# Decode-token columns of both mixers: moved from a DRAM round trip to selection matmuls, with buffer re-homing and retimed mixer threads

A Trainium2 kernel in Tile, reviewed for correctness before it was run.

## The reference

~~~python
import jax, jax.numpy as jnp
from jax import lax
import numpy as np
D_MODEL = 2048
BATCH = 1
SEQ = 256
DEPTH = 1
DEC_BATCH = 8
DEC_SEQ = 1
PAST_LEN = 2048
PAGE_SIZE = 128
N_META = 16
H_RET = 8
DK_RET = D_MODEL // H_RET
DV_RET = D_MODEL // H_RET
DK_HG = 128
H_HG = D_MODEL // DK_HG
DV_HG = D_MODEL // H_HG
D_FF = ((8 * D_MODEL // 3 + 127) // 128) * 128
CHUNK_RET = 128
CHUNK_HG = 64
N_PROJ = 10
ALPHA = (2 * DEPTH) ** 0.25
BETA = (8 * DEPTH) ** -0.25
LN_EPS = 1e-5
ROPE_BASE = 10000.0
kernel_name = "hybrid_retention_hgrn2_macaron_step"
def layer_norm(x, g, b):
    xf = x.astype(jnp.float32)
    mu = jnp.mean(xf, axis=-1, keepdims=True)
    var = jnp.mean(jnp.square(xf - mu), axis=-1, keepdims=True)
    return ((xf - mu) * lax.rsqrt(var + LN_EPS)).astype(x.dtype) * g + b
def head_layer_norm(o):
    of = o.astype(jnp.float32)
    mu = jnp.mean(of, axis=-1, keepdims=True)
    var = jnp.mean(jnp.square(of - mu), axis=-1, keepdims=True)
    return ((of - mu) * lax.rsqrt(var + LN_EPS)).astype(o.dtype)
def head_rms_norm(o, g):
    of = o.astype(jnp.float32)
    ms = jnp.mean(jnp.square(of), axis=-1, keepdims=True)
    return (of * lax.rsqrt(ms + LN_EPS)).astype(o.dtype) * g
def swiglu(x, w_gate, w_up, w_down):
    return (jax.nn.silu(x @ w_gate) * (x @ w_up)) @ w_down
def rotary(x, pos):
    d = x.shape[-1]
    inv = ROPE_BASE ** (-jnp.arange(0, d, 2, dtype=jnp.float32) / d)
    ang = pos.astype(jnp.float32)[:, None] * inv[None, :]
    cos = jnp.cos(ang)[None, :, None, :].astype(x.dtype)
    sin = jnp.sin(ang)[None, :, None, :].astype(x.dtype)
    x1, x2 = x[..., 0::2], x[..., 1::2]
    return jnp.stack([x1 * cos - x2 * sin, x1 * sin + x2 * cos], axis=-1).reshape(x.shape)
def retention_log_decay():
    return jnp.log(1.0 - 2.0 ** (-5.0 - jnp.arange(H_RET, dtype=jnp.float32)))
def retention_chunk(S, q, k, v):
    C = q.shape[2]
    lg = retention_log_decay()
    idx = jnp.arange(C, dtype=jnp.float32)
    rel = idx[:, None] - idx[None, :]
    D = jnp.where(rel >= 0, jnp.exp(lg[:, None, None] * jnp.maximum(rel, 0.0)), 0.0).astype(q.dtype)
    inner = jnp.einsum('bhid,bhjd->bhij', q, k) * D
    q_dec = q * jnp.exp(lg[:, None] * (idx + 1.0))[:, :, None].astype(q.dtype)
    o = jnp.einsum('bhij,bhjv->bhiv', inner, v) + jnp.einsum('bhid,bhdv->bhiv', q_dec, S)
    k_dec = k * jnp.exp(lg[:, None] * (C - 1.0 - idx))[:, :, None].astype(k.dtype)
    S_new = jnp.exp(lg * C)[:, None, None].astype(S.dtype) * S + jnp.einsum('bhjd,bhjv->bhdv', k_dec, v)
    return S_new.astype(S.dtype), o
def hgrn2_chunk(S, q, k, v, logf):
    C = q.shape[2]
    b = jnp.cumsum(logf.astype(jnp.float32), axis=2)
    causal = jnp.tril(jnp.ones((C, C), dtype=bool))
    diff = b[:, :, :, None, :] - b[:, :, None, :, :]
    decay = jnp.exp(jnp.where(causal[None, None, :, :, None], diff, -jnp.inf)).astype(q.dtype)
    A = jnp.einsum('bhid,bhjd,bhijd->bhij', q, k, decay)
    o = jnp.einsum('bhij,bhjv->bhiv', A, v) + jnp.einsum('bhid,bhdv->bhiv', q * jnp.exp(b).astype(q.dtype), S)
    b_last = b[:, :, -1:, :]
    k_dec = k * jnp.exp(b_last - b).astype(k.dtype)
    S_new = jnp.exp(b_last[:, :, 0, :, None]) * S + jnp.einsum('bhjd,bhjv->bhdv', k_dec, v)
    return S_new.astype(S.dtype), o
def chunked_scan(chunk_fn, S0, seqs, chunk):
    S, o_meta = chunk_fn(S0, *[a[:, :, :N_META] for a in seqs])
    rest = [a[:, :, N_META:] for a in seqs]
    n = rest[0].shape[2] // chunk
    def to_chunks(a):
        B, H, L, d = a.shape
        return jnp.moveaxis(a.reshape(B, H, n, chunk, d), 2, 0)
    def step(carry, xs):
        return chunk_fn(carry, *xs)
    S, o_rest = lax.scan(step, S, tuple(to_chunks(a) for a in rest))
    B, H = o_rest.shape[1], o_rest.shape[2]
    o_rest = jnp.moveaxis(o_rest, 0, 2).reshape(B, H, n * chunk, o_rest.shape[-1])
    return S, jnp.concatenate([o_meta, o_rest], axis=2)
def token_mixer(x, pos, s_ret, s_hg, prompt, w_in, lb, hg_norm_g, w_out):
    B, L, _ = x.shape
    q_r, k_r, v_r, g_r, q_h, f_h, i_h, g_h, a_r, a_h = jnp.split(x @ w_in, N_PROJ, axis=-1)
    def to_heads(a, h):
        return jnp.swapaxes(a.reshape(B, L, h, -1), 1, 2)
    q_r = jnp.swapaxes(rotary(q_r.reshape(B, L, H_RET, DK_RET), pos), 1, 2)
    k_r = jnp.swapaxes(rotary(k_r.reshape(B, L, H_RET, DK_RET), pos), 1, 2) * (DK_RET ** -0.5)
    v_r = to_heads(v_r, H_RET)
    f = lb + (1.0 - lb) * jax.nn.sigmoid(f_h.astype(jnp.float32))
    logf = to_heads(jnp.log(f), H_HG)
    k_h = to_heads((1.0 - f).astype(x.dtype), H_HG)
    q_h = to_heads(jax.nn.silu(q_h), H_HG)
    i_h = to_heads(i_h, H_HG)
    if prompt:
        s_ret, o_r = chunked_scan(retention_chunk, s_ret, (q_r, k_r, v_r), CHUNK_RET)
        s_hg, o_h = chunked_scan(hgrn2_chunk, s_hg, (q_h, k_h, i_h, logf), CHUNK_HG)
    else:
        s_ret, o_r = retention_chunk(s_ret, q_r, k_r, v_r)
        s_hg, o_h = hgrn2_chunk(s_hg, q_h, k_h, i_h, logf)
    o_r = head_layer_norm(jnp.swapaxes(o_r, 1, 2)).reshape(B, L, D_MODEL) * jax.nn.silu(g_r)
    o_h = head_rms_norm(jnp.swapaxes(o_h, 1, 2), hg_norm_g.reshape(H_HG, DV_HG)).reshape(B, L, D_MODEL) * jax.nn.silu(g_h)
    y = jax.nn.sigmoid(a_r) * o_r + jax.nn.sigmoid(a_h) * o_h
    return y @ w_out, s_ret, s_hg
def decoder_layer(x, pos, s_ret, s_hg, prompt, ln1_g, ln1_b, f1_g, f1_u, f1_d, w_in, lb, hg_norm_g,
                  w_out, ln2_g, ln2_b, f2_g, f2_u, f2_d, ln3_g, ln3_b):
    x = layer_norm(ALPHA * x + 0.5 * swiglu(x, f1_g, f1_u, f1_d), ln1_g, ln1_b)
    m, s_ret, s_hg = token_mixer(x, pos, s_ret, s_hg, prompt, w_in, lb, hg_norm_g, w_out)
    x = layer_norm(ALPHA * x + m, ln2_g, ln2_b)
    x = layer_norm(ALPHA * x + 0.5 * swiglu(x, f2_g, f2_u, f2_d), ln3_g, ln3_b)
    return x, s_ret, s_hg
def setup_inputs(seed: int = 0) -> dict:
    key = jax.random.key(seed)
    ks = jax.random.split(key, 21)
    f32 = jnp.float32
    sD = D_MODEL ** -0.5
    sF = D_FF ** -0.5
    def nrm(k, shape, scale):
        return jax.random.normal(k, shape, f32) * scale
    return {
        "x_prompt": nrm(ks[0], (BATCH, SEQ, D_MODEL), 1.0),
        "x_sample": nrm(ks[1], (DEC_BATCH, DEC_SEQ, D_MODEL), 1.0),
        "state_ret": nrm(ks[2], (DEPTH, DEC_BATCH, H_RET, DK_RET, DV_RET), 0.5),
        "state_hgrn": nrm(ks[3], (DEPTH, DEC_BATCH, H_HG, DK_HG, DV_HG), 0.5),
        "meta_tokens": nrm(ks[4], (N_META, D_MODEL), 1.0),
        "ln1_g": 1.0 + nrm(ks[5], (DEPTH, D_MODEL), 0.02),
        "ln1_b": nrm(ks[6], (DEPTH, D_MODEL), 0.02),
        "ffn1_w_gate": nrm(ks[7], (DEPTH, D_MODEL, D_FF), sD),
        "ffn1_w_up": nrm(ks[8], (DEPTH, D_MODEL, D_FF), sD),
        "ffn1_w_down": nrm(ks[9], (DEPTH, D_FF, D_MODEL), sF * BETA),
        "w_in": nrm(ks[10], (DEPTH, D_MODEL, N_PROJ * D_MODEL), sD),
        "hgrn_lb_logits": nrm(ks[11], (DEPTH + 1, D_MODEL), 0.1),
        "hgrn_norm_g": 1.0 + nrm(ks[12], (DEPTH, D_MODEL), 0.02),
        "w_out": nrm(ks[13], (DEPTH, D_MODEL, D_MODEL), sD * BETA),
        "ln2_g": 1.0 + nrm(ks[14], (DEPTH, D_MODEL), 0.02),
        "ln2_b": nrm(ks[15], (DEPTH, D_MODEL), 0.02),
        "ffn2_w_gate": nrm(ks[16], (DEPTH, D_MODEL, D_FF), sD),
        "ffn2_w_up": nrm(ks[17], (DEPTH, D_MODEL, D_FF), sD),
        "ffn2_w_down": nrm(ks[18], (DEPTH, D_FF, D_MODEL), sF * BETA),
        "ln3_g": 1.0 + nrm(ks[19], (DEPTH, D_MODEL), 0.02),
        "ln3_b": nrm(ks[20], (DEPTH, D_MODEL), 0.02),
    }
def reference(x_prompt, x_sample, state_ret, state_hgrn, meta_tokens, ln1_g, ln1_b, ffn1_w_gate,
              ffn1_w_up, ffn1_w_down, w_in, hgrn_lb_logits, hgrn_norm_g, w_out, ln2_g, ln2_b,
              ffn2_w_gate, ffn2_w_up, ffn2_w_down, ln3_g, ln3_b):
    B = x_prompt.shape[0]
    dt = x_prompt.dtype
    lb_all = jnp.cumsum(jax.nn.softmax(hgrn_lb_logits.astype(jnp.float32), axis=0), axis=0)
    meta = jnp.broadcast_to(meta_tokens.astype(dt)[None], (B, N_META, D_MODEL))
    hp = jnp.concatenate([meta, x_prompt], axis=1)
    hs = x_sample
    pos_p = jnp.arange(N_META + SEQ, dtype=jnp.int32)
    pos_s = PAST_LEN + jnp.arange(DEC_SEQ, dtype=jnp.int32)
    rp_list, rs_list, gp_list, gs_list = [], [], [], []
    for l in range(DEPTH):
        lp = (ln1_g[l], ln1_b[l], ffn1_w_gate[l], ffn1_w_up[l], ffn1_w_down[l], w_in[l], lb_all[l],
              hgrn_norm_g[l], w_out[l], ln2_g[l], ln2_b[l], ffn2_w_gate[l], ffn2_w_up[l],
              ffn2_w_down[l], ln3_g[l], ln3_b[l])
        s_ret0 = jnp.zeros((B, H_RET, DK_RET, DV_RET), dt)
        s_hg0 = jnp.zeros((B, H_HG, DK_HG, DV_HG), dt)
        hp, rp, gp = decoder_layer(hp, pos_p, s_ret0, s_hg0, True, *lp)
        hs, rs, gs = decoder_layer(hs, pos_s, state_ret[l], state_hgrn[l], False, *lp)
        rp_list.append(rp)
        rs_list.append(rs)
        gp_list.append(gp)
        gs_list.append(gs)
    y_prompt = hp[:, N_META:]
    y_sample = hs
    state_ret_prompt = jnp.stack(rp_list, axis=0)
    state_ret_sample = jnp.stack(rs_list, axis=0)
    state_hgrn_prompt = jnp.stack(gp_list, axis=0)
    state_hgrn_sample = jnp.stack(gs_list, axis=0)
    return (y_prompt, y_sample, state_ret_prompt, state_ret_sample, state_hgrn_prompt, state_hgrn_sample)
_drawn_inputs = setup_inputs
def setup_inputs(seed=0):
    import zlib
    import numpy as np
    out = dict(_drawn_inputs(seed))
    spreads = {}
    factors = {'hgrn_norm_g': 8.0, 'ln2_g': 2.744, 'ln2_b': 2.709, 'ln3_g': 2.912, 'ln3_b': 2.871}
    for name, (base, spread) in spreads.items():
        noise = np.random.default_rng([zlib.crc32(name.encode()), seed]).standard_normal(out[name].shape)
        drawn = base * np.exp(spread * noise) if base else spread * noise
        out[name] = __import__('jax').numpy.asarray(drawn.astype(out[name].dtype))
    for name, factor in factors.items():
        out[name] = (out[name] * factor).astype(out[name].dtype)
    return out
~~~

## The kernel before

This version gave wrong values:

~~~text
output 0 (1, 256, 2048): relative error 1.563e-06 (under 2e-2 is asked for); farthest at (0, 216, 1531): -6.49170446395874 for -6.4917311668396
output 1 (8, 1, 2048): relative error 1.154e-01 (under 2e-2 is asked for); farthest at (2, 0, 920): 1.6387853622436523 for 3.160907506942749
output 2 (1, 1, 8, 256, 256): relative error 1.212e-06 (under 2e-2 is asked for); farthest at (0, 0, 7, 105, 236): -0.7772853970527649 for -0.7772796750068665
output 3 (1, 8, 8, 256, 256): relative error 9.142e-08 (under 2e-2 is asked for); farthest at (0, 0, 5, 249, 250): -1.152719497680664 for -1.1527202129364014
output 4 (1, 1, 16, 128, 128): relative error 1.259e-06 (under 2e-2 is asked for); farthest at (0, 0, 9, 36, 66): 0.9632904529571533 for 0.9632965922355652
output 5 (1, 8, 16, 128, 128): relative error 5.097e-07 (under 2e-2 is asked for); farthest at (0, 4, 0, 121, 31): 0.9191958904266357 for 0.9192036390304565
~~~

Parts that the change does not touch are left out, as marked.

~~~python
import math
from contextlib import ExitStack
import numpy as np
import concourse.bass as bass
import concourse.tile as tile
from concourse import mybir
from concourse._compat import with_exitstack
F32 = mybir.dt.float32
F32R = mybir.dt.float32r
U8 = mybir.dt.uint8
AF = mybir.ActivationFunctionType
ALU = mybir.AluOpType
PSUM = bass.MemoryType.PSUM
DRAM = bass.MemoryType.DRAM
P = 128
D = 2048
KC = D // P
DFF = 5504
FC = DFF // P
NMETA, SEQ, NS = 16, 256, 8
LP = NMETA + SEQ
T = LP + NS
TL = T - NMETA
PAST = 2048
HR, HG = 8, 16
ALPHA = 2.0 ** 0.25
EPS = 1e-5
U = 8
WT = U * P + 64
XT = 576
Y_SPACED = 0
PARTS = (0, 32, 64)
XL = {T: 296, T + 2: 284, TL: 288, TL + 2: 288}
HL = {T: 296, TL: 288}
SG = {T: 296, TL: TL}
WARM = 7
PE_CENTRED = 11
KSC = 1.0 / 16.0
LEVELS = (1, 2, 4, 8, 16, 32, 64)
MASKED = 5
MASKS = {1: [0], 2: [1, MASKED], 4: [2], 8: [3], 16: [4]}
W_LEVEL = 6
SCORES = ((0, 0, SEQ, P), (SEQ, P - NMETA, 2 * P - P + NMETA, P), (2 * SEQ - P + NMETA, SEQ - NMETA, NMETA, LP - 2 * P))
NSC = SCORES[2][0] + SCORES[2][2]
GAMMA = [1.0 - 2.0 ** (-5.0 - h) for h in range(HR)]
# ... lines 46 to 55 left out
QKV_ORDER = ["f", "q_h", "i_h", "q_r", "k_r", "v_r"]
LIVE = {"q_r", "q_h", "g_r", "g_h", "a_r", "a_h"}
PART = {"q_r": 0, "k_r": 1, "v_r": 2, "g_r": 3, "q_h": 4, "f": 5, "i_h": 6, "g_h": 7, "a_r": 8, "a_h": 9}
# ... lines 59 to 74 left out
def in_places():
    shift = []
    for g in in_groups():
        shift += [4 if len(g) == 2 and g[0][0] in LIVE else 0] * (KC * len(g) // U)
    return shift
def block_order(groups, nk):
    return [(k, m) for g in groups for k in range(nk) for m in g]
@with_exitstack
def trunk(ctx: ExitStack, tc: tile.TileContext, A, O):
    nc = tc.nc
    cst = ctx.enter_context(tc.tile_pool(name="cst", bufs=1))
    xp = ctx.enter_context(tc.tile_pool(name="xp", bufs=1))
    rp = ctx.enter_context(tc.tile_pool(name="rp", bufs=1))
    wp = ctx.enter_context(tc.tile_pool(name="wp", bufs=3))
    ps_a = ctx.enter_context(tc.tile_pool(name="ps_a", bufs=4, space=PSUM))
    ps_m = ctx.enter_context(tc.tile_pool(name="ps_m", bufs=4, space=PSUM))
    drp = ctx.enter_context(tc.tile_pool(name="drp", bufs=2, space=DRAM))
    ctx.enter_context(tc.manual_schedule(engines={mybir.EngineType.PE}))
    def acc_bank(name):
        return ps_a.tile([P, 512], F32, tag="acc", name=name)
    def mx_bank(name):
        return ps_m.tile([P, 512], F32, tag="mx", name=name)
    ident = cst.tile([P, P], F32, tag="ident", name="ident")
    ones = cst.tile([P, P], F32, tag="ones", name="ones")
    ones_r = cst.tile([P, P], F32R, tag="ones_r", name="ones_r")
    eps_l = cst.tile([P, 1], F32, tag="eps_l", name="eps_l")
    eps_h = cst.tile([P, 1], F32, tag="eps_h", name="eps_h")
    lnp = cst.tile([P, 6, KC], F32, tag="lnp", name="lnp")
    lbt = cst.tile([P, 2, KC], F32, tag="lbt", name="lbt")
    ngt = cst.tile([P, KC], F32, tag="ngt", name="ngt")
    lb = cst.tile([P, KC], F32, tag="lb", name="lb")
    olb = cst.tile([P, KC], F32, tag="olb", name="olb")
    dec = cst.tile([P, 3, HR], F32, tag="dec", name="dec")
    sel = cst.tile([P, NS], F32, tag="sel", name="sel")
    msk = cst.tile([P, MASKED + 1, 2 * P], U8, tag="msk", name="msk")
    lnb = cst.tile([P, 2, 2, KC], F32R, tag="lnb", name="lnb")
    nc.vector.memset(ones, 1.0)
    nc.scalar.copy(ones_r, ones)
    nc.vector.memset(eps_l, 4.0 * EPS)
    nc.vector.memset(eps_h, EPS)
    def turn(n):
        return tc.high_priority(offset=tc.tile_snap_priority() + 100 * (9 - n))
    def stream(w_dram, at_once=False, places=None):
        n_units = w_dram.shape[0]
        state = {"u": -1, "j": U, "hi": None, "lo": None}
        def load(u, parts=((0, U, tc.high_priority),)):
            raw = wp.tile([P, U, P], F32, tag="raw", name=f"raw{u}", bufs=3)
            at = places[u] if places else 0
            hi, lo = (
                wp.tile([P, WT], F32R, tag=tag, name=f"{tag}{u}")[:, at : at + U * P].rearrange("p (b c) -> p b c", b=U)
                for tag in ("whi", "wlo"))
            src = w_dram[u].rearrange("p (b c) -> p b c", b=U)
            for j0, j1, when in parts:
                with when():
                    nc.sync.dma_start(raw[:, j0:j1, :], src[:, j0:j1, :])
                    nc.scalar.copy(hi[:, j0:j1, :], raw[:, j0:j1, :])
                    nc.vector.tensor_tensor(out=lo[:, j0:j1, :], in0=raw[:, j0:j1, :], in1=hi[:, j0:j1, :].bitcast(F32), op=ALU.subtract)
            return hi, lo
        def block():
# ... lines 134 to 141 left out
        if at_once:
            state["hi"], state["lo"] = load(0, ((0, 2, lambda: turn(1)), (2, U, lambda: turn(2))))
            state["u"] = state["j"] = 0
        return block
    def dense(block, nk, outs, xhi, xlo, cols=slice(0, T), hook=None):
        n = len(outs)
        for k in range(nk):
# ... lines 149 to 155 left out
            if hook is not None:
                hook(k)
    def split(hi, lo, x):
        nc.scalar.copy(hi, x)
        nc.vector.tensor_tensor(out=lo, in0=x, in1=hi.bitcast(F32), op=ALU.subtract)
    def sums(out, hilo, part=slice(None)):
        for i, x in enumerate(hilo):
            nc.tensor.matmul(out, ones_r, x[:, part], start=i == 0, stop=i == 1)
    def mul(out, a, b):
        nc.vector.tensor_tensor(out=out, in0=a, in1=b, op=ALU.mult)
    def add(out, a, b):
        nc.vector.tensor_tensor(out=out, in0=a, in1=b, op=ALU.add)
    def sub(out, a, b):
        nc.vector.tensor_tensor(out=out, in0=a, in1=b, op=ALU.subtract)
    def rsqrt(tile_of, sums, scale, eps):
        v = tile_of("rv")
        r = tile_of("rr")
# ... lines 173 to 181 left out
    def x_tiles(c, which, n=T):
        t = xp.tile([P, XT if c < KC - 1 else XT + 40], F32R, tag=f"x{c}", name=f"x{which}_{c}")
        xh[c], xl[c] = t[:, :n], t[:, XL[n] : XL[n] + n]
    def row_tile(name, n=T):
        return rp.tile([P, n], F32, tag=name, name=name)
    class Norm:
# ... lines 188 to 263 left out
        def first(self, block, outs):
# ... lines 265 to 271 left out
            for i, o in enumerate(outs):
                wgb = rp.tile([P, 2], F32, tag=f"wgb{i}", name="wgb")
# ... lines 274 to 290 left out
        def finish(self, out):
# ... lines 292 to 314 left out
            yo = ctx.enter_context(tc.tile_pool(name="yo", bufs=1))
            for c0 in range(0, KC, 2):
                y = yo.tile([P, 2, n], F32, tag=f"y{c0}", name=f"y{c0}")
# ... lines 318 to 322 left out
    def ffn(i, block, w_dn, which, before=None):
        n = T if before is None else TL
        cols = slice(0, n)
        with tc.tile_pool(name=f"h{i}", bufs=1) as hp:
            hh, hl = [None] * FC, [None] * FC
            for gn, grp in enumerate(ffn_up_groups()):
# ... lines 329 to 335 left out
                for j in range(ng):
                    m = grp[j][1]
                    sg = hp.tile([P, SG[n]], F32, tag="sg", name=f"sg{m}", bufs=2)[:, :n]
                    nc.scalar.activation(sg, outs[j][:, :n], AF.Silu)
                    mul(sg, sg, outs[ng + j][:, :n])
                    ht = hp.tile([P, XT], F32R, tag=f"h{m}", name=f"h{m}")
                    hh[m], hl[m] = ht[:, :n], ht[:, HL[n] : HL[n] + n]
                    split(hh[m], hl[m], sg)
            if before is not None:
                warm = hp.tile([P, 1], F32, tag="warm", name="warm")
# ... lines 346 to 348 left out
            for m in range(KC):
                o = acc_bank(f"dn{m}")
                norm.ahead(m)
                dense(block, FC, [o], hh, hl, cols, (lambda k: k == 6 and norm.shift()) if m == 1 else None)
                norm.chunk(m, o[:, :n])
        return norm
    with tc.tile_pool(name="inp", bufs=2) as ip:
        def tokens(queue, c0, c1):
            x0 = ip.tile([P, c1 - c0, T], F32, tag=f"x0{c0}", name=f"x0{c0}", bufs=1)
            queue.dma_start(x0, A["x"][:, c0:c1, :])
            for c in range(c0, c1):
                x_tiles(c, 0)
                split(xh[c], xl[c], x0[:, c - c0, :])
        pw = mx_bank("pw")
        for _ in range(WARM):
            nc.tensor.matmul(pw[:, :P], ones, ones, start=True, stop=True)
        up1 = stream(A["w_up1"], at_once=True)
        for n, queue, c0, c1 in ((0, nc.scalar, 0, 1), (3, nc.sync, 1, 2), (4, nc.sync, 2, 4), (5, nc.sync, 4, 6)):
            with turn(n):
                tokens(queue, c0, c1)
        for c0, c1 in ((6, 8), (8, 12), (12, KC)):
            tokens(nc.sync, c0, c1)
        mf = ip.tile([P, MASKED + 1, 2 * P], F32, tag="mf", name="mf", bufs=1)
        nc.sync.dma_start(mf[:, :MASKED, :], A["msk"])
        even = ip.tile([P, 1], F32, tag="even", name="even", bufs=1)
        nc.vector.tensor_reduce(out=even, in_=mf[:, 0, :], op=ALU.max, axis=mybir.AxisListType.X)
        nc.vector.tensor_copy(mf[:, MASKED, :], mf[:, 1, :])
        nc.vector.tensor_scalar(out=mf[:, 1, :], in0=mf[:, 1, :], scalar1=even, scalar2=None, op0=ALU.mult)
        sub(mf[:, MASKED, :], mf[:, MASKED, :], mf[:, 1, :])
        nc.vector.tensor_copy(msk, mf)
    nc.sync.dma_start(lnp, A["lnp"])
    nc.sync.dma_start(lbt, A["lb"])
    nc.sync.dma_start(ngt, A["ng"])
    nc.sync.dma_start(ident, A["ident"])
    nc.sync.dma_start(dec, A["dec"])
    nc.sync.dma_start(sel, A["sel"])
    norm1 = ffn(1, up1, A["w_dn1"], 1)
    with tc.tile_pool(name="yp", bufs=1) as yp:
        yh, yl = [None] * KC, [None] * KC
        with tc.tile_pool(name="mp", bufs=1) as mp:
            rows = {n: (r if isinstance(r, list) else [r]) for n, r in {
                "cos": "d0", "sin": "d1", "gs": ["d2", "d3"], "gt": ["d4", "d5"], "y": "d6", "rot": ["d7", "d8"],
                "sro": "d9", "osh": "d10", "osr": "d11", "vtl": "d11", "T2": "d12", "T4": "d13", "sqh": "ls1", "sq2": "ls2", "kth": "d14", "hhi": "d14", "hlo": "d15", "pr0": "d14", "pr1": "d15", "pr2": "d10", "rhi": "ls2", "rlo": "lnc",
                "sqr": "lnq", "hmean": "lnc", "rv": "rv", "rr": "rr", "rt": "rt",
            }.items()}
            def tmp(name, shape=(P, T), bufs=1, dt=F32, tag=None):
                if name in rows:
                    rows[name] = rows[name][1:] + rows[name][:1]
                    return rp.tile(list(shape), dt, tag=rows[name][-1], name=name)
                return mp.tile(list(shape), dt, tag=tag or name, name=name, bufs=bufs)
            mxl = mp.tile([P, KC], F32, tag="mxl", name="mxl")
            nc.vector.tensor_tensor(out=mxl, in0=lbt[:, 0, :], in1=lbt[:, 1, :], op=ALU.max)
# ... lines 401 to 404 left out
            nc.vector.reciprocal(mxl, mxl)
            mul(lb, lbt[:, 0, :], mxl)
            nc.vector.tensor_scalar(out=olb, in0=lb, scalar1=-1.0, scalar2=1.0, op0=ALU.mult, op1=ALU.add)
            cos, sin = tmp("cos"), tmp("sin")
            nc.sync.dma_start(cos, A["cos"])
            nc.sync.dma_start(sin, A["sin"])
            block = stream(A["w_in"], places=in_places())
            st = {}
            on_r, on_h = {}, {}
            done_r, done_h = set(), set()
            qdh = tmp("qdh", (P, 2, NS * 32))
            qdr = tmp("qdr", (P, 2, NS * 32))
            nc.gpsimd.memset(qdh, 0.0)
            nc.gpsimd.memset(qdr, 0.0)
            vs3, ks3 = tmp("vs3", (P, 2, P), dt=F32R), tmp("ks3", (P, 2, P), dt=F32R)
            ss3 = tmp("ss3", (P, NMETA), dt=F32R)
            vm3, km3 = tmp("vm3", (P, 2, P), dt=F32R), tmp("km3", (P, P), dt=F32R)
            for t in (vs3[:, 0, :], vs3[:, 1, :], ks3[:, 0, :], ks3[:, 1, :], vm3[:, 0, :], vm3[:, 1, :], km3, ss3):
                nc.scalar.copy(t, qdh[:, 0, : t.shape[-1]])
            def stack(tile_of, src, lo_at):
                hi_at = [at for at in PARTS if at != lo_at]
                first, other, low = (tile_of(slice(at, at + NMETA)) for at in hi_at + [lo_at])
                nc.scalar.copy(first, src)
                nc.scalar.copy(other, src)
                nc.vector.tensor_tensor(out=low, in0=src, in1=first.bitcast(F32), op=ALU.subtract)
            def to_columns(rows, width, on, tag):
                scr = drp.tile([NS, width], F32, tag=tag + "d", name=tag + "d")
                for e in range(2):
                    nc.sync.dma_start(scr[4 * e : 4 * e + 4, :], rows[4 * e : 4 * e + 100 : 33, :])
                for c in range(width // P):
                    nc.sync.dma_start(on[:, c, SEQ:TL], scr[:, c * P : (c + 1) * P].rearrange("b p -> p b"))
            threads = []
            def pump(_=None):
                for th in list(threads):
                    th[1] -= 1
                    if th[1] <= 0:
                        th[1] = next(th[0], None)
                        if th[1] is None:
                            threads.remove(th)
            def start(gen, wait):
                threads.append([gen, wait])
            def project(groups):
                for grp in groups:
                    n = grp[0][0]
                    if len(grp) == 4:
                        outs = norm1.first(block, [acc_bank(f"pj_{n}{c}") for n, c in grp])
                    else:
                        bank = mx_bank if grp[0] == ("i_h", 0) else acc_bank
                        outs = [bank(f"pj_{n}{c}") for n, c in grp]
                        dense(block, KC, outs, xh, xl, slice(NMETA, T) if n in LIVE else slice(0, T), pump)
                    for j in range(0, len(grp), 2):
                        n = grp[j][0]
                        w0 = NMETA if n in LIVE and len(grp) == 4 else 0
                        w1 = w0 + (TL if n in LIVE else T)
                        evacuate(n, grp[j][1], grp[j + 1][1], outs[j][:, w0:w1], outs[j + 1][:, w0:w1])
            def evacuate(n, c0, c1, o0, o1):
                if n == "f":
                    f = tmp("f", (P, 2, T))
                    k = tmp("k", (P, 2, T))
                    for j, (c, o) in enumerate(((c0, o0), (c1, o1))):
                        nc.scalar.activation(f[:, j, :], o, AF.Sigmoid)
                        nc.vector.tensor_scalar(
                            out=f[:, j, :], in0=f[:, j, :], scalar1=olb[:, c : c + 1], scalar2=lb[:, c : c + 1],
                            op0=ALU.mult, op1=ALU.add)
                    nc.vector.tensor_scalar(out=k, in0=f, scalar1=-1.0, scalar2=1.0, op0=ALU.mult, op1=ALU.add)
                    st["f"], st["k"] = f, k
                elif n == "q_h":
                    q = tmp("q", (P, 2, TL))
                    for j, o in enumerate((o0, o1)):
                        nc.scalar.activation(q[:, j, :], o, AF.Sigmoid)
                        mul(q[:, j, :], q[:, j, :], o)
                    st["q"] = q
                elif n == "i_h":
                    v = tmp("v", (P, 2, T))
                    nc.scalar.copy(v[:, 0, :], o0)
                    nc.scalar.copy(v[:, 1, :], o1)
                    start(mix_hg(c0 // 2, st["f"], st["k"], st["q"], v), 3)
                elif n in ("q_r", "k_r"):
                    sc, w, x0 = (1.0, TL, NMETA) if n == "q_r" else (KSC, T, 0)
                    r = tmp(n, (P, 2, w))
                    for j, (a, b, op) in enumerate(((cos, sin, ALU.subtract), (sin, cos, ALU.add))):
                        t = tmp("rot", (P, w), bufs=2)
                        nc.vector.scalar_tensor_tensor(out=r[:, j, :], in0=o0, scalar=sc, in1=a[:, x0:], op0=ALU.mult, op1=ALU.mult)
                        nc.vector.scalar_tensor_tensor(out=t, in0=o1, scalar=sc, in1=b[:, x0:], op0=ALU.mult, op1=ALU.mult)
                        nc.vector.tensor_tensor(out=r[:, j, :], in0=r[:, j, :], in1=t, op=op)
                    st[n] = r
                elif n == "v_r":
                    v = tmp("v", (P, 2, T))
                    nc.scalar.copy(v[:, 0, :], o0)
                    nc.scalar.copy(v[:, 1, :], o1)
                    start(mix_ret(c0 // 2, st["q_r"], st["k_r"], v), 3)
                elif n in ("g_r", "g_h"):
                    sg = tmp("gs", (P, TL), bufs=2)
                    t = tmp("gt", (P, TL), bufs=2)
                    nc.scalar.activation(sg, o0, AF.Sigmoid)
                    mul(t, sg, o0)
                    sa = tmp("gs", (P, TL), bufs=2)
                    nc.scalar.activation(sa, o1, AF.Sigmoid)
                    mul(t, t, sa)
                    u, e = divmod(c0, 2)
                    while u not in (done_r if n == "g_r" else done_h):
                        pump()
                    if n == "g_r":
                        y = tmp("y", (P, TL))
                        mul(y, t, on_r[u][:, e, :])
                        st["y"] = y
                    else:
                        y = st["y"]
                        nc.vector.scalar_tensor_tensor(
                            out=t, in0=t, scalar=ngt[:, c0 : c0 + 1], in1=on_h[u][:, e, :], op0=ALU.mult, op1=ALU.mult)
                        add(y, y, t)
                        at = HL[TL] if c0 < Y_SPACED else TL
                        yt = yp.tile([P, 2 * at], F32R, tag=f"y{c0}", name=f"y{c0}")
                        yh[c0], yl[c0] = yt[:, :TL], yt[:, at : at + TL]
                        split(yh[c0], yl[c0], y)
            NB2 = LP - 2 * P
            BLOCKS = ((0, P), (P, P), (2 * P, T - 2 * P))
            def rows_out(src, width, tag):
                scr = drp.tile([NS, width], F32, tag=tag + "d", name=tag + "d")
                nc.sync.dma_start(scr, src)
                return scr
            def mix_hg(u, f, k, q, v):
                Q = tmp("Q", (P, 2, SEQ))
                K = tmp("K", (P, 2, LP))
# ... lines 529 to 558 left out
                for s in LEVELS:
# ... lines 560 to 594 left out
                    Tn = tmp(f"T{2 * s}", (P, 2, m))
                    mul(Tn, t2[:, :, :, 0], t2[:, :, :, 1])
                    Tt = Tn
                    if s == 1:
                        q4 = Q.rearrange("p h (n t i) -> p h n t i", t=2, i=2)[:, :, :, 1, :]
                        hilo = [tmp("prod" + t, (P, 2, SEQ), dt=F32R, tag=t) for t in ("smh", "vbh")]
                        for j in range(2):
                            pr = tmp(f"pr{j}", (P, SEQ))
                            mul(pr.rearrange("p (h n i) -> p h n i", h=2, i=2), q4,
                                K[:, :, NMETA + j :: 4].unsqueeze(3).to_broadcast([P, 2, SEQ // 4, 2]))
                            split(hilo[0][:, j], hilo[1][:, j], pr)
                    if s >= 32:
                        for j in range(0, 128 // s, 2):
                            nc.scalar.copy(
                                acc[j * s : (j + 1) * s, :].rearrange("p (x n s) -> p x n s", x=4, s=s)[:, :, j + 1, :],
                                pl[j * s : (j + 1) * s, : 4 * s].rearrange("p (x s) -> p x s", x=4))
                    else:
                        for j, mi in enumerate(MASKS[s]):
                            nc.vector.copy_predicated(
                                acc.rearrange("p (n t s) -> p n t s", t=2, s=s)[:, :, 1, :],
                                msk[:, mi, :].rearrange("p (n s) -> p n s", s=s),
                                pl[:, j * SEQ : (j + 1) * SEQ].rearrange("p (n s) -> p n s", s=s))
                    yield W_LEVEL + 2 * (s == 1)
                on = tmp("on_h", (P, 2, TL), bufs=2)
                on_h[u] = on
                for h in range(2):
                    kt = tmp("kth", (P, 2, P))
                    pt = mx_bank("ptk")
                    for b, (t0, n) in enumerate(((NMETA, P), (NMETA + P, P), (0, NMETA))):
                        nc.tensor.transpose(pt[:n, b * P : (b + 1) * P], K[:, h, t0 : t0 + n], ident)
                    nc.scalar.copy(kt, pt[:, : 2 * P].rearrange("p (b f) -> p b f", b=2))
                    stack(lambda r: km3[r, :], pt[:NMETA, 2 * P : 3 * P], 64)
                    vb = tmp("vbh", (P, NS, P))
                    nc.sync.dma_start(vb, vrow[h].partition_broadcast(P))
                    sm = tmp("smh", (P, NS, P))
                    nc.sync.dma_start(sm, A["sg"][2 * u + h])
                    for b in range(NS):
                        nc.scalar.activation(sm[:, b, :], sm[:, b, :], AF.Copy, scale=f[:, h, LP + b : LP + b + 1])
                        nc.vector.scalar_tensor_tensor(
                            out=sm[:, b, :], in0=vb[:, b, :], scalar=k[:, h, LP + b : LP + b + 1], in1=sm[:, b, :],
                            op0=ALU.mult, op1=ALU.add)
                    nc.sync.dma_start(O["sgs"][2 * u + h], sm)
                    yield 8
                    S = tmp("Sh", (P, 3, P))
                    pst = mx_bank("pst")
                    nc.tensor.matmul(pst[:, 0:P], km3, vm3[:, h, :], start=True, stop=True)
                    nc.tensor.matmul(pst[:, P : 2 * P], kt[:, 0, :], vt[:, h, 0, :], start=True, stop=True)
                    nc.tensor.matmul(pst[:, 2 * P : 3 * P], kt[:, 1, :], vt[:, h, 1, :], start=True, stop=True)
                    nc.scalar.copy(S[:, 0, :], pst[:, :P])
                    for b in range(2):
                        nc.vector.scalar_tensor_tensor(
                            out=S[:, b + 1, :], in0=S[:, b, :], scalar=Tt[:, h, b : b + 1],
                            in1=pst[:, (b + 1) * P : (b + 2) * P], op0=ALU.mult, op1=ALU.add)
                    nc.sync.dma_start(O["sgp"][2 * u + h], S[:, 2, :])
                    yield 10
                    pq = mx_bank("pq")
                    for b in range(NS):
                        j = 32 * (b % 4)
                        nc.tensor.matmul(
                            pq[j : j + 32, :P], qdh[:, h, 32 * b : 32 * b + 32], sm[:, b, :],
                            start=b < 4, stop=b >= 4, tile_position=(0, j))
                    os = tmp("osh", (P, P))
                    nc.scalar.copy(os, pq[:, :P])
                    to_columns(os, P, on[:, h : h + 1], f"oh{h}")
                    yield 4
                    po = mx_bank("po")
                    for b in range(2):
                        o = po[:, b * P : (b + 1) * P]
                        nc.tensor.matmul(o, vt[:, h, b, :], acc[:, (2 * h + b) * P : (2 * h + b + 1) * P], start=True, stop=False)
                        nc.tensor.matmul(o, S[:, b, :], Q[:, h, b * P : (b + 1) * P], start=False, stop=True)
                    nc.scalar.copy(on[:, h, :SEQ], po[:, :SEQ])
                    sq = tmp("sqh", (P, TL))
                    nc.scalar.activation(sq, on[:, h, :], AF.Square)
                    hilo = tmp("hhi", (P, TL), dt=F32R), tmp("hlo", (P, TL), dt=F32R)
                    split(*hilo, sq)
                    yield 7
                    pv = mx_bank("pv")
                    sums(pv[:, :TL], hilo)
                    r = rsqrt(lambda name: tmp(name, (P, TL)), pv[:, :TL], 1.0 / P, eps_h)
                    mul(on[:, h, :], on[:, h, :], r)
                done_h.add(u)
            def mix_ret(u, q, k, v):
                vh, vl = tmp("vtr", (P, 2, 2, 2, P), dt=F32R).rearrange("p e b c f -> e p b c f")
                kh, kl = tmp("ktr", (P, 2, 2, 2, P), dt=F32R).rearrange("p e b c f -> e p b c f")
                vtl = tmp("vtl", (P, 2, P))
                dt = tmp("dtab", (P, NSC), bufs=3, tag="smr")
                nc.sync.dma_start(dt, A["dtab"][u])
                for c in range(2):
                    pt = mx_bank("pt")
                    for b, (t0, n) in enumerate(BLOCKS):
                        nc.tensor.transpose(pt[:n, b * P : (b + 1) * P], v[:, c, t0 : t0 + n], ident)
                    split(vh[:, :, c, :], vl[:, :, c, :], pt[:, : 2 * P].rearrange("p (b f) -> p b f", b=2))
                    nc.scalar.copy(vtl[: BLOCKS[2][1], c, :], pt[: BLOCKS[2][1], 2 * P : 3 * P])
                    stack(lambda r: vs3[r, c, :], vtl[:NB2, c, :], 32)
                    yield 1
                    pt = mx_bank("pt")
                    for b, (t0, n) in enumerate(BLOCKS):
                        nc.tensor.transpose(pt[:n, b * P : (b + 1) * P], k[:, c, t0 : t0 + n], ident)
                    for b in range(2):
                        kb, d = pt[:, b * P : (b + 1) * P], dec[:, b, u : u + 1]
                        nc.vector.tensor_scalar(out=kh[:, b, c, :], in0=kb, scalar1=d, scalar2=None, op0=ALU.mult)
                        nc.vector.scalar_tensor_tensor(
                            out=kl[:, b, c, :], in0=kb, scalar=d, in1=kh[:, b, c, :].bitcast(F32), op0=ALU.mult, op1=ALU.subtract)
                    ktl = tmp("sro", (P, P))
                    nc.scalar.activation(ktl[:NB2, :], pt[:NB2, 2 * P : 3 * P], AF.Copy, scale=dec[:NB2, 2, u : u + 1])
                    stack(lambda r: ks3[r, c, :], ktl[:NB2, :], 64)
                    yield 2
                nc.vector.tensor_copy(qdr[:, :, 0 : NS * 32 : 33], q[:, :, SEQ:])
                vrow = rows_out(vtl[16:24].rearrange("p c f -> p (c f)"), 256, "vr")
                psc = mx_bank("psc")
                for b, (col, l0, n, nk) in enumerate(SCORES):
                    for c in range(2):
                        nc.tensor.matmul(
                            psc[:nk, col : col + n], k[:, c, b * P : b * P + nk], q[:, c, l0 : l0 + n],
                            start=c == 0, stop=c == 1)
                c2 = SCORES[2][0]
                sch = tmp("sch", (P, c2), dt=F32R)
                mul(dt[:, :c2], psc[:, :c2], dt[:, :c2])
                nc.scalar.copy(sch, dt[:, :c2])
                scl = tmp("scl", (P, c2), dt=F32R)
                nc.vector.tensor_tensor(out=scl[:, :c2], in0=dt[:, :c2], in1=sch.bitcast(F32), op=ALU.subtract)
                mul(dt[:NB2, c2:], psc[:NB2, c2:NSC], dt[:NB2, c2:])
                stack(lambda r: ss3[r, :], dt[:NB2, c2:], 64)
                yield 2
                for c in range(2):
                    pst = mx_bank("psr")
                    for b in range(2):
                        for i, (a, x) in enumerate(((kh, vh), (kh, vl), (kl, vh))):
                            nc.tensor.matmul(
                                pst[:, :256], a[:, b, c, :], x[:, b].rearrange("p c f -> p (c f)"), start=b + i == 0, stop=False)
                    nc.tensor.matmul(pst[:, :256], ks3[:, c, :], vs3.rearrange("p c f -> p (c f)"), start=False, stop=True)
                    so = tmp("sro", (P, 256))
                    nc.scalar.copy(so, pst[:, :256])
                    nc.sync.dma_start(O["srp"][u, c], so)
                    yield 2
                os = tmp("osr", (P, 256))
                for e in range(2):
                    vb = tmp("vbr", (P, 4, 256), tag="ktr")
                    nc.sync.dma_start(vb, vrow[4 * e : 4 * e + 4, :].partition_broadcast(P))
                    sms = []
                    for c in range(2):
                        sm = tmp("smr", (P, 4, 256), bufs=3)
                        sms.append(sm)
                        nc.sync.dma_start(sm, A["sr"][u, c, :, 4 * e : 4 * e + 4, :])
                        nc.scalar.mul(sm, sm, GAMMA[u])
                        for j in range(4):
                            t = LP + 4 * e + j
                            nc.vector.scalar_tensor_tensor(
                                out=sm[:, j, :], in0=vb[:, j, :], scalar=k[:, c, t : t + 1], in1=sm[:, j, :],
                                op0=ALU.mult, op1=ALU.add)
                        nc.sync.dma_start(O["srs"][u, c, :, 4 * e : 4 * e + 4, :], sm)
                    yield 12
                    pq = mx_bank("pqr")
                    for c in range(2):
                        for j in range(4):
                            b = 4 * e + j
                            nc.tensor.matmul(
                                pq[32 * j : 32 * j + 32, :256], qdr[:, c, 32 * b : 32 * b + 32], sms[c][:, j, :],
                                start=c == 0, stop=c == 1, tile_position=(0, 32 * j))
                    if e == 0:
                        nc.scalar.copy(os, pq[:, :256])
                    else:
                        add(os, os, pq[:, :256])
                on = tmp("on_r", (P, 2, TL), bufs=2)
                on_r[u] = on
                to_columns(os, 256, on, "or")
                yield 4
                for c in range(2):
                    po = mx_bank("por")
                    for b, (col, l0, n, _) in enumerate(SCORES[:2]):
                        for i, (x, w) in enumerate(((vh, sch), (vl, sch), (vh, scl))):
                            nc.tensor.matmul(
                                po[:, l0 : l0 + n], x[:, b, c, :], w[:, col : col + n], start=b + i == 0, stop=False)
                    l0 = SCORES[2][1]
                    nc.tensor.matmul(po[:, l0 : l0 + NMETA], vs3[:, c, :], ss3, start=False, stop=True)
                    nc.scalar.copy(on[:, c, :SEQ], po[:, :SEQ])
                    yield 1
                sm_ = tmp("sqr", (P, TL))
                add(sm_, on[:, 0, :], on[:, 1, :])
                yield 6
                pm = mx_bank("pm")
                nc.tensor.matmul(pm[:, :TL], ones, sm_, start=True, stop=True)
                mean = tmp("hmean", (P, TL))
                nc.scalar.mul(mean, pm[:, :TL], 1.0 / 256)
                sqs = tmp("sqr", (P, TL)), tmp("sq2", (P, TL))
                for c in range(2):
                    sub(on[:, c, :], on[:, c, :], mean)
                    nc.scalar.activation(sqs[c], on[:, c, :], AF.Square)
                add(sqs[0], sqs[0], sqs[1])
                hilo = tmp("rhi", (P, TL), dt=F32R), tmp("rlo", (P, TL), dt=F32R)
                split(*hilo, sqs[0])
                yield 7
                pv = mx_bank("pvr")
                sums(pv[:, :TL], hilo)
                r = rsqrt(lambda name: tmp(name, (P, TL)), pv[:, :TL], 1.0 / 256, eps_h)
                for c in range(2):
                    mul(on[:, c, :], on[:, c, :], r)
                done_r.add(u)
            for u in range(HR):
# ... lines 794 to 797 left out
        block = stream(A["w_out"], places=[48] * (KC * KC // U))
        norm2 = Norm(2, TL, True, True)
        for gn, grp in enumerate(out_groups()):
            outs = [acc_bank(f"wo{m}") for m in grp]
            norm2.ahead(grp[0])
            dense(block, KC, outs, yh, yl, slice(0, TL), (lambda k: k == 6 and norm2.shift()) if gn == 1 else None)
            for m, o in zip(grp, outs):
                norm2.chunk(m, o[:, :TL])
    norm3 = ffn(2, stream(A["w_up2"]), A["w_dn2"], 3, norm2)
    norm3.finish(O["y"])
def _pack(order, block):
    n = len(order)
    assert n % U == 0
    out = np.empty((n // U, P, U, P), np.float32)
    for i, (k, m) in enumerate(order):
        out[i // U, :, i % U, :] = block(k, m)
    return out.reshape(n // U, P, U * P)
def _tables():
    inv = (np.float32(10000.0) ** (-np.arange(0, 256, 2, dtype=np.float32) / np.float32(256))).astype(np.float32)
    pos = np.concatenate([np.arange(LP), np.full(NS, PAST)]).astype(np.float32)
    ang = (pos[None, :] * inv[:, None]).astype(np.float32).astype(np.float64)
    cos, sin = np.cos(ang).astype(np.float32), np.sin(ang).astype(np.float32)
# ... lines 820 to 844 left out
def _layout(inp):
    I = {k: np.asarray(v) for k, v in inp.items()}
    A = _tables()
# ... lines 848 to 873 left out
_OUTS = {
# ... lines 875 to 880 left out
def kernel(**inputs):
# ... lines 882 to 885 left out
    A = {
        n: nc.dram_tensor(f"in_{n}", a.shape, mybir.dt.from_np(a.dtype), kind="ExternalInput").ap()
        for n, a in arrays.items()
    }
    O = {n: nc.dram_tensor(f"out_{n}", s, F32, kind="ExternalOutput").ap() for n, s in _OUTS.items()}
# ... lines 891 to 901 left out
~~~

## The change

The outputs of the eight decode tokens sit on scattered partitions of `os`. The change turns them into columns with a matmul against the selection matrix `sel` (with `os` split into two F32R halves for retention) instead of bouncing them through DRAM. They land beside the prompt columns in the same PSUM bank, so one copy evacuates both. Retention's mean also goes through split F32R sums, `dtab` moves to the rotary scratch rows, `ktr` joins the `smr` ring, and the second HGRN2 thread starts later.

~~~diff
--- before.py
+++ after.py
@@ -105,8 +105,9 @@
     lb = cst.tile([P, KC], F32, tag="lb", name="lb")
     olb = cst.tile([P, KC], F32, tag="olb", name="olb")
     dec = cst.tile([P, 3, HR], F32, tag="dec", name="dec")
     sel = cst.tile([P, NS], F32, tag="sel", name="sel")
+    sel_r = cst.tile([P, NS], F32R, tag="sel_r", name="sel_r")
     msk = cst.tile([P, MASKED + 1, 2 * P], U8, tag="msk", name="msk")
     lnb = cst.tile([P, 2, 2, KC], F32R, tag="lnb", name="lnb")
     nc.vector.memset(ones, 1.0)
     nc.scalar.copy(ones_r, ones)
@@ -381,15 +382,16 @@
     nc.sync.dma_start(ngt, A["ng"])
     nc.sync.dma_start(ident, A["ident"])
     nc.sync.dma_start(dec, A["dec"])
     nc.sync.dma_start(sel, A["sel"])
+    nc.scalar.copy(sel_r, sel)
     norm1 = ffn(1, up1, A["w_dn1"], 1)
     with tc.tile_pool(name="yp", bufs=1) as yp:
         yh, yl = [None] * KC, [None] * KC
         with tc.tile_pool(name="mp", bufs=1) as mp:
             rows = {n: (r if isinstance(r, list) else [r]) for n, r in {
                 "cos": "d0", "sin": "d1", "gs": ["d2", "d3"], "gt": ["d4", "d5"], "y": "d6", "rot": ["d7", "d8"],
-                "sro": "d9", "osh": "d10", "osr": "d11", "vtl": "d11", "T2": "d12", "T4": "d13", "sqh": "ls1", "sq2": "ls2", "kth": "d14", "hhi": "d14", "hlo": "d15", "pr0": "d14", "pr1": "d15", "pr2": "d10", "rhi": "ls2", "rlo": "lnc",
+                "sro": "d9", "osh": "d10", "osr": "d11", "vtl": "d11", "T2": "d12", "T4": "d13", "sqh": "ls1", "sq2": "ls2", "kth": "d14", "hhi": "d14", "hlo": "d15", "pr0": "d14", "pr1": "d15", "pr2": "d10", "rhi": "ls2", "orh": "ls2", "orl": "lnc", "dtab": ["d7", "d8"], "rlo": "lnc",
                 "sqr": "lnq", "hmean": "lnc", "rv": "rv", "rr": "rr", "rt": "rt",
             }.items()}
             def tmp(name, shape=(P, T), bufs=1, dt=F32, tag=None):
                 if name in rows:
@@ -426,14 +428,8 @@
                 first, other, low = (tile_of(slice(at, at + NMETA)) for at in hi_at + [lo_at])
                 nc.scalar.copy(first, src)
                 nc.scalar.copy(other, src)
                 nc.vector.tensor_tensor(out=low, in0=src, in1=first.bitcast(F32), op=ALU.subtract)
-            def to_columns(rows, width, on, tag):
-                scr = drp.tile([NS, width], F32, tag=tag + "d", name=tag + "d")
-                for e in range(2):
-                    nc.sync.dma_start(scr[4 * e : 4 * e + 4, :], rows[4 * e : 4 * e + 100 : 33, :])
-                for c in range(width // P):
-                    nc.sync.dma_start(on[:, c, SEQ:TL], scr[:, c * P : (c + 1) * P].rearrange("b p -> p b"))
             threads = []
             def pump(_=None):
                 for th in list(threads):
                     th[1] -= 1
@@ -477,9 +473,9 @@
                 elif n == "i_h":
                     v = tmp("v", (P, 2, T))
                     nc.scalar.copy(v[:, 0, :], o0)
                     nc.scalar.copy(v[:, 1, :], o1)
-                    start(mix_hg(c0 // 2, st["f"], st["k"], st["q"], v), 3)
+                    start(mix_hg(c0 // 2, st["f"], st["k"], st["q"], v), 25 if c0 == 2 else 3)
                 elif n in ("q_r", "k_r"):
                     sc, w, x0 = (1.0, TL, NMETA) if n == "q_r" else (KSC, T, 0)
                     r = tmp(n, (P, 2, w))
                     for j, (a, b, op) in enumerate(((cos, sin, ALU.subtract), (sin, cos, ALU.add))):
@@ -633,9 +629,9 @@
                         nc.vector.scalar_tensor_tensor(
                             out=sm[:, b, :], in0=vb[:, b, :], scalar=k[:, h, LP + b : LP + b + 1], in1=sm[:, b, :],
                             op0=ALU.mult, op1=ALU.add)
                     nc.sync.dma_start(O["sgs"][2 * u + h], sm)
-                    yield 8
+                    yield 9
                     S = tmp("Sh", (P, 3, P))
                     pst = mx_bank("pst")
                     nc.tensor.matmul(pst[:, 0:P], km3, vm3[:, h, :], start=True, stop=True)
                     nc.tensor.matmul(pst[:, P : 2 * P], kt[:, 0, :], vt[:, h, 0, :], start=True, stop=True)
@@ -654,32 +650,33 @@
                             pq[j : j + 32, :P], qdh[:, h, 32 * b : 32 * b + 32], sm[:, b, :],
                             start=b < 4, stop=b >= 4, tile_position=(0, j))
                     os = tmp("osh", (P, P))
                     nc.scalar.copy(os, pq[:, :P])
-                    to_columns(os, P, on[:, h : h + 1], f"oh{h}")
-                    yield 4
+                    yield 3
                     po = mx_bank("po")
                     for b in range(2):
                         o = po[:, b * P : (b + 1) * P]
                         nc.tensor.matmul(o, vt[:, h, b, :], acc[:, (2 * h + b) * P : (2 * h + b + 1) * P], start=True, stop=False)
                         nc.tensor.matmul(o, S[:, b, :], Q[:, h, b * P : (b + 1) * P], start=False, stop=True)
-                    nc.scalar.copy(on[:, h, :SEQ], po[:, :SEQ])
+                    nc.tensor.matmul(po[:, SEQ:TL], os, sel, start=True, stop=True)
                     sq = tmp("sqh", (P, TL))
-                    nc.scalar.activation(sq, on[:, h, :], AF.Square)
+                    nc.scalar.activation(sq, po[:, :TL], AF.Square)
                     hilo = tmp("hhi", (P, TL), dt=F32R), tmp("hlo", (P, TL), dt=F32R)
                     split(*hilo, sq)
+                    nc.scalar.copy(on[:, h, :], po[:, :TL])
                     yield 7
                     pv = mx_bank("pv")
                     sums(pv[:, :TL], hilo)
                     r = rsqrt(lambda name: tmp(name, (P, TL)), pv[:, :TL], 1.0 / P, eps_h)
                     mul(on[:, h, :], on[:, h, :], r)
                 done_h.add(u)
             def mix_ret(u, q, k, v):
                 vh, vl = tmp("vtr", (P, 2, 2, 2, P), dt=F32R).rearrange("p e b c f -> e p b c f")
-                kh, kl = tmp("ktr", (P, 2, 2, 2, P), dt=F32R).rearrange("p e b c f -> e p b c f")
+                kh, kl = tmp("ktr", (P, 2, 2, 2, P), dt=F32R, bufs=3, tag="smr").rearrange("p e b c f -> e p b c f")
                 vtl = tmp("vtl", (P, 2, P))
-                dt = tmp("dtab", (P, NSC), bufs=3, tag="smr")
-                nc.sync.dma_start(dt, A["dtab"][u])
+                dts = [tmp("dtab", (P, SEQ)), tmp("dtab", (P, NSC - SEQ))]
+                for d, at in zip(dts, (0, SEQ)):
+                    nc.sync.dma_start(d, A["dtab"][u, :, at : at + d.shape[1]])
                 for c in range(2):
                     pt = mx_bank("pt")
                     for b, (t0, n) in enumerate(BLOCKS):
                         nc.tensor.transpose(pt[:n, b * P : (b + 1) * P], v[:, c, t0 : t0 + n], ident)
@@ -708,14 +705,15 @@
                             psc[:nk, col : col + n], k[:, c, b * P : b * P + nk], q[:, c, l0 : l0 + n],
                             start=c == 0, stop=c == 1)
                 c2 = SCORES[2][0]
                 sch = tmp("sch", (P, c2), dt=F32R)
-                mul(dt[:, :c2], psc[:, :c2], dt[:, :c2])
-                nc.scalar.copy(sch, dt[:, :c2])
                 scl = tmp("scl", (P, c2), dt=F32R)
-                nc.vector.tensor_tensor(out=scl[:, :c2], in0=dt[:, :c2], in1=sch.bitcast(F32), op=ALU.subtract)
-                mul(dt[:NB2, c2:], psc[:NB2, c2:NSC], dt[:NB2, c2:])
-                stack(lambda r: ss3[r, :], dt[:NB2, c2:], 64)
+                for d, at, n in zip(dts, (0, SEQ), (SEQ, c2 - SEQ)):
+                    mul(d[:, :n], psc[:, at : at + n], d[:, :n])
+                    split(sch[:, at : at + n], scl[:, at : at + n], d[:, :n])
+                tail = dts[1][:NB2, c2 - SEQ :]
+                mul(tail, psc[:NB2, c2:NSC], tail)
+                stack(lambda r: ss3[r, :], tail, 64)
                 yield 2
                 for c in range(2):
                     pst = mx_bank("psr")
                     for b in range(2):
@@ -728,9 +726,9 @@
                     nc.sync.dma_start(O["srp"][u, c], so)
                     yield 2
                 os = tmp("osr", (P, 256))
                 for e in range(2):
-                    vb = tmp("vbr", (P, 4, 256), tag="ktr")
+                    vb = tmp("vbr", (P, 4, 256))
                     nc.sync.dma_start(vb, vrow[4 * e : 4 * e + 4, :].partition_broadcast(P))
                     sms = []
                     for c in range(2):
                         sm = tmp("smr", (P, 4, 256), bufs=3)
@@ -754,27 +752,32 @@
                     if e == 0:
                         nc.scalar.copy(os, pq[:, :256])
                     else:
                         add(os, os, pq[:, :256])
+                hilo = tmp("orh", (P, 256), dt=F32R), tmp("orl", (P, 256), dt=F32R)
+                split(*hilo, os)
+                yield 5
                 on = tmp("on_r", (P, 2, TL), bufs=2)
                 on_r[u] = on
-                to_columns(os, 256, on, "or")
-                yield 4
                 for c in range(2):
                     po = mx_bank("por")
                     for b, (col, l0, n, _) in enumerate(SCORES[:2]):
                         for i, (x, w) in enumerate(((vh, sch), (vl, sch), (vh, scl))):
                             nc.tensor.matmul(
                                 po[:, l0 : l0 + n], x[:, b, c, :], w[:, col : col + n], start=b + i == 0, stop=False)
                     l0 = SCORES[2][1]
                     nc.tensor.matmul(po[:, l0 : l0 + NMETA], vs3[:, c, :], ss3, start=False, stop=True)
-                    nc.scalar.copy(on[:, c, :SEQ], po[:, :SEQ])
+                    for i, x in enumerate(hilo):
+                        nc.tensor.matmul(po[:, SEQ:TL], x[:, c * P : (c + 1) * P], sel_r, start=i == 0, stop=i == 1)
+                    nc.scalar.copy(on[:, c, :], po[:, :TL])
                     yield 1
                 sm_ = tmp("sqr", (P, TL))
                 add(sm_, on[:, 0, :], on[:, 1, :])
+                hilo = tmp("rhi", (P, TL), dt=F32R), tmp("rlo", (P, TL), dt=F32R)
+                split(*hilo, sm_)
                 yield 6
                 pm = mx_bank("pm")
-                nc.tensor.matmul(pm[:, :TL], ones, sm_, start=True, stop=True)
+                sums(pm[:, :TL], hilo)
                 mean = tmp("hmean", (P, TL))
                 nc.scalar.mul(mean, pm[:, :TL], 1.0 / 256)
                 sqs = tmp("sqr", (P, TL)), tmp("sq2", (P, TL))
                 for c in range(2):
~~~

## The check

The check is the build for the chip, then a run in the instruction-level simulator with its race detector on. The run must end, and the outputs must be finite and agree with the reference within bounds. The ways it can end:

A. it passes
B. a data race: two accesses to the same memory (SBUF, PSUM or DRAM) that nothing orders, a PSUM bank conflict among them
C. a semaphore race: a wait that different increments can meet, or an increment or clear that is not ordered with a wait and can change what the wait sees
D. deadlock or hang: instructions wait on each other for ever, whether the build finds the cycle, the simulator stops, or the run times out
E. NaN or inf turns up in an output or on the way
F. wrong values: finite, but they differ from the reference by more than the check allows
G. a read of memory that was never written or still holds another tile's data, or an access out of bounds
H. the build refuses the kernel: no space, an operand or instruction that the hardware rules do not allow, or a check of the builder such as low-precision accumulation
I. the chip stops the program with an error

## The review, before the run

**Thread order over shared tiles (the likely old fault).** `qdh`, `vm3` and `km3` are single tiles that every `mix_hg` thread rewrites. Dependencies follow code order, so if unit 1 fills `qdh` before unit 0's last `pq` is emitted, the result is silently wrong and no race is reported.
- Each dense group pumps 16 times. Six groups separate the `i_h` of units 0 and 1, assuming the hidden group list runs in `QKV_ORDER`. Count pumps from unit 0's `start`, and let Y be the hidden waits.
- Before: unit 0's h=1 `pq` fell at 3+44+Y+29+8+10 = 94+Y. Unit 1 began at 96+3 = 99, so Y above about 5 breaks it.
- The old error fits one HGRN2 head using another head's q. The states are right, the prompt is right, and the sample is off by 0.115. Decode output is dominated by (q·k)v with positive-mean q, so a wrong q still correlates at about 0.85.
- After: `pq` is at 95+Y and unit 1 begins at 96+25 = 121, which is safe for Y up to about 26. A correct prompt before bounds Y near 15 through `vm3`.
- For unit 2, the four gate groups should make the gap 160 pumps. It then starts near 259, against unit 1's last `pq` near 213+Y.

**Selection matmul.** `qdr` and `qdh` hold q at column 33b, so sample b lands on row 32(b%4)+b. All 128 rows of `pq` are written and the others are exact zeros. `matmul(po[:, SEQ:TL], os, sel)` gives [128, 8], as wanted. The contents of `sel` are hidden; it was already loaded with shape [P, NS].

**PSUM.** The selection matmul's `start=True` in `po` clears written bits of the whole bank, but not data (the Trainium skill, "PSUM — Partial Sum Buffer"). Prompt accumulation is finished by then in both mixers. In retention the prompt's matmul with `stop=True` writes only columns 240:256, but columns 0:256 were already read that way. Square and copy read columns 0:264, all written.

**Retention scratch.**
- `orh`/`orl` take `ls2`/`lnc`. Their last readers are the `por` matmuls, before `rhi`/`rlo` are written.
- `hmean` on `lnc` follows the sums that read `rlo`; `sq2` on `ls2` follows `rhi`.
- Retention threads last about 59 pumps against at least 96 between starts, so they do not overlap.

**`dtab`.** 256 and 160 columns fit the 281-wide rows `d7`/`d8`. They are consumed at about pump 57; the next `rot` comes near 112. Slices agree: `psc` 256:400 with 144 columns, tail 400:416 with `dts[1][:16, 144:160]`. Reusing `d` as the decay scalar does not harm `dts`.

**`smr` ring.** `ktr` is 4 KiB, like `sm`. The fourth allocation waits for the `psr` matmuls, which are earlier in PE order. `vbr` takes over the space of the old `ktr` tag.

**Slot deadlock.** `f` has one buffer and unit 1 writes it before unit 0's last read in code. That read needs `smh` free, so h=0's `pq` must precede the first PE instruction that depends on unit 1's `f`, which is in unit 1's thread. It moves from 65+Y to 66+Y, against unit 1's start at 121. The per-head total stays 29.

**Space.** The only net growth is `sel_r`, one padded small tile. SBUF looks heavily packed, so this is not free of risk.

**Dtypes and numerics.** `sel_r` is written by `nc.scalar.copy`, like `ones_r`, and 0/1 is exact. High and low F32R parts are both summed, so the mean keeps ample precision against 2e-2.

**Least trusted place:** the hand-counted waits (`25 if c0 == 2`, `yield 9`) over `qdh` and the one-buffer `f`, because part of the schedule is hidden.

A 0.80, B 0.01, C 0.01, D 0.05, E 0.01, F 0.06, G 0.01, H 0.05, I 0.00
Forecast: A

## The result

The version passed the check. It also gave the right result on a Trainium2 chip.

## Why

**Sample path.** The earlier run had only output 1 wrong (1.154e-01). The prompt output and all four states were right to 1.6e-06 or better. So the fault most likely lay between the updated states and the sample columns. Besides small changes to the waits inside the threads and the split of retention's mean, this change alters two things there: when unit 1's HGRN2 thread starts, and how the columns are formed.

**Thread order.** `qdh` is one tile for all `mix_hg` threads, and `pq` reads `qdh[:, h, 32 * b : 32 * b + 32]`. Dependencies follow code order, so an early rewrite is ordered but wrong, and no race appears.

Count pumps from unit 0's `start`, with Y for waits in lines left out. Unit 0's second `pq` was emitted at 3+44+Y+29+18 = 94+Y. If six groups of 16 pumps separate the two `i_h` groups, unit 1 began at 99. Now `pq` falls at 95+Y and `25 if c0 == 2` puts unit 1 at 121.

If `vm3` and `qdh` are both written in a thread's first step, the earlier right prompt states bound Y: the second `pst` at 84+Y came no later than 99. That puts the new `pq` at about 110 at most. With the new waits, a start wait of 3 would reopen the overlap for Y above about 4.

**Selection matmul.** `qdr` carries sample b at column 33b, and `qdh`, whose fill is left out, must do the same, so its row in `pq` is 32(b%4)+b. The 32-wide lhsT blocks are zero elsewhere, and every row of `pq` is written. `nc.tensor.matmul(po[:, SEQ:TL], os, sel, start=True, stop=True)` therefore needs a 0/1 `sel` whose column b has its one on row 32(b%4)+b. Its contents are left out, but the passing output 1 supports them. A missing row in `pq` would have been a read of memory that was never written or still holds another tile's data, at the copy into `os`.

**PSUM.** In retention the prompt accumulates over columns 0:256 with a single start. Only afterwards does `start=i == 0` open the selection sum in 256:264 of the same bank. The Trainium skill, "PSUM — Partial Sum Buffer", says such a start clears the bank's written bits and not its data. Placed between the b=0 and b=1 prompt matmuls, on the chip it would have made the first b=1 matmul overwrite instead of add.

**Shared rows.** On `ls2` the order is `orh`, `rhi`, `sq2`, then `rhi` again. The first `rhi` follows the `por` matmuls, `sq2` follows the sums into `pm`, and the second `rhi` follows `add(sqs[0], sqs[0], sqs[1])`. On `lnc`, `hmean` is computed from `pm`, whose sums are the last reader of `rlo`. Each writer comes after the previous reader in code, so the slots turn without a cycle.

**`dtab` and `smr`.** The two pieces are 256 and 160 columns, inside the 281-wide `d7` and `d8`. They cover 0:256 and 256:416, and the tail is 400:416. `ktr` takes one of three equal slots. The fourth allocation reuses it after the `psr` matmuls, which stand earlier in code.

**Numerics.** In retention, `os` and the mean's input are each split into high and low F32R halves, and both halves are summed against `sel_r` or `ones_r`. Dropping the low half would leave only F32R precision; how much that costs was not run.

**Not settled.** No run changes only the start wait or only the column path. The old fault may be the `qdh` overwrite, or something in the removed `to_columns` path. The row arithmetic of `rows[4 * e : 4 * e + 100 : 33, :]` looks right, and a DRAM bounce for `vrow` gave right states, which favours the first. Y, the write of `qdh` and the group list are in lines left out.

## On a chip

This version also gave the right result on a Trainium2 chip, so for this kernel the two agreed in that run. In general a simulator pass does not by itself show how written bits behave on silicon: the Trainium skill's PSUM page measures them per 32-partition quadrant and column, with no error raised when one group clears another's bits.

## The review in hindsight

The forecast was right. The deciding step was counting pumps for the single `qdh` tile: `pq` at 94+Y against a start at 99 before, and 95+Y against 121 after. Using the correct prompt states to bound Y through `vm3` turned a hidden number into a usable limit. The order on `ls2` and `lnc` also holds line by line. The slot argument for `f` agrees with a build that found no deadlock, but it rests on the assumed group order and on Y.

Two steps were weaker than they read. "a wrong q still correlates at about 0.85" was not derived, and nothing printed supports the number. The review also never weighed the removed `to_columns` as a rival cause of the old wrong sample output, although the same change deletes it. Neither step affects the forecast, because the new code is sound under both explanations.

## What to carry to other kernels

When software threads are interleaved by counted waits and rewrite one shared tile, count the emission point of the last reader against the next thread's first writer; dependencies follow code order, so an early overwrite can give wrong values and no race. A new tile of a one-buffer tag is a different case: its first write waits for the old tile's release, so the thing to check there is deadlock. Use the outputs that were right in a failed run to bound what cannot be seen. When a new accumulation group joins a bank in use, check that its start comes after the other group's last accumulating matmul, since the start clears the bank's written bits, on the quadrants it writes, but not its data.
